# A change to a kernel

A Trainium2 kernel in Tile. Each change is traced through the code before it is run; then its result is given, and at the end why.

## The inputs

From the reference program:

~~~python
D_MODEL = 2048
BATCH = 1
SEQ = 512
DEPTH = 1
GRID_W = 64
CTX_LEN = 256
D_HGRN = 1024
HGRN_HEADS = 8
HGRN_HEAD_DIM = D_HGRN // HGRN_HEADS
CHUNK = 64
D_POOL = 512
POOL_WINDOWS = (2, 4, 8, 16)
POOL_GROUP = D_POOL // len(POOL_WINDOWS)
D_CONV = 512
D_FF = 5632
D_IN = 5 * D_HGRN + D_POOL + 3 * D_CONV
ALPHA = (2 * DEPTH) ** 0.25
BETA = (8 * DEPTH) ** -0.25
EPS = 1e-6
F_MIN = 1e-30
F32 = jnp.float32
kernel_name = 'hybrid_hgrn2_pool_shortconv_dit'
_first_inputs = setup_inputs
_narrow_inputs = setup_inputs
_drawn_inputs = setup_inputs
def setup_inputs(seed: int = 0):
    key = jax.random.key(seed)
    ks = iter(jax.random.split(key, 24))
    def nrm(shape, s):
        return s * jax.random.normal(next(ks), shape, F32)
    D = D_MODEL
    return {
        'x': nrm((BATCH, SEQ, D), 1.0),
        'c': nrm((BATCH, D), 1.0),
        'ctx': nrm((BATCH, CTX_LEN, D), 1.0),
        'c_ctx': nrm((D,), 1.0),
        'w_ada': nrm((DEPTH, D, 6 * D), 0.5 * D ** -0.5),
        'b_ada': nrm((DEPTH, 6 * D), 0.01),
        'w_in': nrm((DEPTH, D, D_IN), D ** -0.5),
        'lb_logits': nrm((2, DEPTH, D_HGRN), 0.5),
        'hgrn_norm_w': 1.0 + nrm((DEPTH, D_HGRN), 0.02),
        'pool_w': nrm((DEPTH, len(POOL_WINDOWS), POOL_GROUP, POOL_GROUP), POOL_GROUP ** -0.5),
        'pool_scale': 1.0 + nrm((DEPTH, D_POOL), 0.1),
        'conv_w': nrm((DEPTH, 3, D_CONV), 3 ** -0.5),
        'w_out': nrm((DEPTH, D, D), BETA * D ** -0.5),
        'ln1_g': 1.0 + nrm((DEPTH, D), 0.02),
        'ln1_b': nrm((DEPTH, D), 0.02),
        'w_up': nrm((DEPTH, D, 2 * D_FF), D ** -0.5),
        'ffn_conv_w': nrm((DEPTH, 3, D_FF), 3 ** -0.5),
        'ffn_conv_b': nrm((DEPTH, D_FF), 0.01),
        'w_down': nrm((DEPTH, D_FF, D), BETA * D_FF ** -0.5),
        'ln2_g': 1.0 + nrm((DEPTH, D), 0.02),
        'ln2_b': nrm((DEPTH, D), 0.02),
    }
def setup_inputs(seed=0):
    import zlib
    import numpy as np
    out = dict(_first_inputs(seed))
    spreads = {}
    factors = {'ctx': 29.852,
     'c_ctx': 8.0,
     'b_ada': 8.0,
     'hgrn_norm_w': 167.369,
     'pool_scale': 30.467,
     'ln1_g': 22.132,
     'ln1_b': 21.603,
     'ffn_conv_b': 200.0,
     'ln2_g': 23.742,
     'ln2_b': 24.108,
     'w_up': 3.088,
     'ffn_conv_w': 3.788,
     'w_down': 3.095}
    for name, (base, spread) in spreads.items():
        noise = np.random.default_rng([zlib.crc32(name.encode()), seed]).standard_normal(out[name].shape)
        drawn = base * np.exp(spread * noise) if base else spread * noise
        out[name] = jnp.asarray(drawn.astype(out[name].dtype))
    for name, factor in factors.items():
        out[name] = (out[name] * factor).astype(out[name].dtype)
    return out
def setup_inputs(seed=0):
    out = dict(_narrow_inputs(seed))
    wider = {'hgrn_norm_w': 3.13, 'pool_scale': 3.13, 'conv_w': 6.85, 'ln2_g': 3.21, 'ln2_b': 3.18}
    for name, times in wider.items():
        mean = out[name].mean()
        out[name] = (mean + times * (out[name] - mean)).astype(out[name].dtype)
    return out
def setup_inputs(seed=0):
    import zlib
    import numpy as np
    out = dict(_drawn_inputs(seed))
    spreads = {}
    factors = {}
    for name, (base, spread) in spreads.items():
        noise = np.random.default_rng([zlib.crc32(name.encode()), seed]).standard_normal(out[name].shape)
        drawn = base * np.exp(spread * noise) if base else spread * noise
        out[name] = jnp.asarray(drawn.astype(out[name].dtype))
    for name, factor in factors.items():
        out[name] = (out[name] * factor).astype(out[name].dtype)
    return out
~~~

## The kernel

This version passes the check below. Parts that the changes do not touch are left out, as marked.

~~~python
from contextlib import ExitStack
import numpy as np
import concourse.bass as bass
import concourse.tile as tile
from concourse import mybir
from concourse.masks import make_identity
F32 = mybir.dt.float32
F32R = mybir.dt.float32r
U8 = mybir.dt.uint8
AF = mybir.ActivationFunctionType
ALU = mybir.AluOpType
PSUM = bass.MemoryType.PSUM
P = 128
D = 2048
KT = D // P
L = 512
LC = 256
NTT = L // P
H = 8
DH = 1024
# ... lines 21 to 36 left out
NB, NU = 4, 2
def vw(ap, dims, off=0):
    return bass.AP(tensor=ap.tensor, offset=ap.offset + off,
                   ap=[list(ap.ap[0])] + [list(d) for d in dims])
def host_constants():
# ... lines 42 to 55 left out
    inv = np.zeros((P, 4, 64), np.float32)
    for g, w in enumerate(POOL_WINDOWS):
        cnt = np.minimum(t + w // 2, 64) - np.maximum(t - w // 2, 0)
        inv[:, g] = (1.0 / cnt.astype(np.float32))[None]
    return {"k_masks": masks, "k_sel": sel, "k_inv": inv}
class Kernel:
    def __init__(self, ctx, tc, I, out):
        self.tc, self.nc, self.I, self.out = tc, tc.nc, I, out
# ... lines 64 to 67 left out
        self.acts = ctx.enter_context(tc.tile_pool(name="acts", bufs=1, side="right"))
        self.dram = ctx.enter_context(tc.tile_pool(name="spill", bufs=1, space=bass.MemoryType.DRAM))
        self.ps = ctx.enter_context(tc.tile_pool(name="ps", bufs=1, space=PSUM))
        self.ahead = 0
    def mmbank(self, name, dt=F32):
        return self.ps.tile([P, 512], dt, name=name, tag="mm", bufs=5)
    def glbank(self, name):
        return self.ps.tile([P, 512], F32, name=name, tag="gl", bufs=3)
    def a2(self, name, dt=F32R, n=512):
        return self.acts.tile([P, n], dt, name=name, tag="a2", bufs=34)
    def wload(self, name, src, n, cols, split=True, lo_engine=None):
        nc = self.nc
        with self.tc.high_priority(offset=self.ahead):
            raw = self.wts.tile([P, n, cols], F32, name=f"wr_{name}", tag="wr", bufs=3)
# ... lines 82 to 84 left out
            hi = self.wts.tile([P, n, cols], F32R, name=f"wh_{name}", tag="wh", bufs=2)
            lo = self.wts.tile([P, n, cols], F32R, name=f"wl_{name}", tag="wl", bufs=2)
            nc.scalar.copy(out=hi, in_=raw)
# ... lines 88 to 90 left out
        mm = self.nc.tensor.matmul
        mm(out=out, lhsT=st[0], rhs=mv[0], start=start, stop=False)
        mm(out=out, lhsT=st[0], rhs=mv[1], start=False, stop=False)
        mm(out=out, lhsT=st[1], rhs=mv[0], start=False, stop=stop)
# ... lines 95 to 109 left out
    def setup(self):
        nc, I, pp = self.nc, self.I, self.persist
# ... lines 112 to 116 left out
        nc.scalar.copy(out=self.ones_r, in_=vw(self.ones[:, :], [[0, 4], [1, 32]]))
# ... lines 118 to 128 left out
        for _, a in parts:
# ... lines 130 to 139 left out
    def setup_columns1(self, pool):
        nc, I, pp = self.nc, self.I, self.persist
# ... lines 142 to 146 left out
        cc = vw(c2, [[1, 2 * KT]])
        sg = pool.tile([P, 2 * KT], F32, name="sg_c")
        nc.scalar.activation(out=sg, in_=cc, func=AF.Sigmoid)
        self.csil = pp.tile([P, 2 * KT], F32, name="csil")
        nc.vector.tensor_tensor(out=self.csil, in0=cc, in1=sg, op=ALU.mult)
# ... lines 152 to 156 left out
        nc, I, pp = self.nc, self.I, self.persist
# ... lines 158 to 164 left out
    def setup_columns3(self, pool):
        nc, I, pp = self.nc, self.I, self.persist
# ... lines 167 to 170 left out
        nc.vector.tensor_copy(out=self.masks, in_=mf)
        self.columns(pool, [("ffn_w0", f(I["ffn_conv_w"][0, 0])), ("ffn_w1", f(I["ffn_conv_w"][0, 1]))], "c")
        self.columns(pool, [("ffn_w2", f(I["ffn_conv_w"][0, 2]))], "d")
        lg = self.cols["lb"]
        e = pp.tile([P, 2 * H], F32, name="lb_e")
        mx = pool.tile([P, 2 * H], F32, name="lb_mx")
# ... lines 177 to 183 stand in the diff
        nc.vector.tensor_tensor(out=pr, in0=e, in1=s, op=ALU.mult)
        self.lb = pp.tile([P, 2 * H], F32, name="lb_lo")
        nc.vector.tensor_tensor(out=self.lb, in0=pr, in1=pr, op=ALU.subtract)
        self.oml = pp.tile([P, 2 * H], F32, name="lb_oml")
        nc.vector.tensor_scalar(out=self.oml, in0=self.lb, scalar1=-1.0, scalar2=1.0,
                                op0=ALU.mult, op1=ALU.add)
    def norm_in(self, src, tiles, rp, name):
        nc = self.nc
        for t, chunks in enumerate(tiles):
            st = rp.tile([P, 4, 6], F32, name=f"st_{name}{t}", tag="st", bufs=2)
            for q, xs in enumerate(chunks):
                nc.vector.bn_stats(out=st[:, q], in_=xs)
            mv = rp.tile([P, 2], F32, name=f"mv_{name}{t}", tag="mv", bufs=2)
            nc.vector.bn_aggr(out=mv, in_=st)
            r = self.rstd(rp, mv[:, 1:2], f"ln_{name}{t}", "ln")
            nmr = rp.tile([P, 1], F32, name=f"nmr_{name}{t}", tag="nmr", bufs=2)
# ... lines 200 to 206 left out
    def load_in(self, xp, rp):
        nc = self.nc
        last = xp.tile([P, NTT, 512], F32, name="x_last", tag="s0", bufs=1)
        self.xn = []
        for t in range(NTT):
            chunks = []
            for j in range(4):
                c = self.a2(f"xn_{t}_{j}", F32) if j < 3 else last[:, t]
                nc.sync.dma_start(out=c, in_=self.I["x"][0, t * P:(t + 1) * P, 512 * j:512 * j + 512])
                chunks.append(c)
            self.xn.append(chunks)
    def place_ctx(self, rp):
        self.cn = []
        for t in range(LC // P):
            self.cn.append([self.a2(f"cn_{t}_{j}", F32) if j < 1 else
                            rp.tile([P, 512], F32, name=f"cn_{t}_{j}", tag="hc", bufs=18) for j in range(4)])
    def ada_first(self, rp, k0, n):
# ... lines 224 to 227 left out
        for q in range(KT // kp):
            pieces = []
            for s in range(2):
                if n == 1:
                    raw = self.a2(f"ada_{k0}_{q}_{s}", F32).rearrange("p (k c) -> p k c", k=kp)
                else:
                    pool, tag = ((self.xp, "k"), (rp, "xn"))[s]
# ... lines 235 to 237 left out
                pieces.append(raw)
# ... lines 239 to 244 left out
        sb = rp.tile([P, nf], F32, name=f"adas_{k0}", tag="adas", bufs=1)
        nc.scalar.copy(out=sb, in_=pa[:, 0:nf])
        pc = self.glbank(f"adac_{k0}")
        for k in range(n):
            nc.tensor.matmul(out=pc[:, 4 * k:4 * k + 4], lhsT=sb[:, k * P:(k + 1) * P], rhs=self.sel[:, 0:4],
                             start=True, stop=True)
        m = self.mods1[:, 4 * k0:4 * (k0 + n)].rearrange("p (k j) -> p k j", j=4)
        pv = pc[:, 0:4 * n].rearrange("p (k j) -> p k j", j=4)
        bc = self.cols["b_ada"]
        nc.vector.tensor_tensor(out=m[:, :, 0:2], in0=pv[:, :, 0:2],
                                in1=vw(bc, [[1, n], [0, 2]], k0), op=ALU.add)
        nc.vector.scalar_tensor_tensor(out=m[:, :, 2:4], in0=pv[:, :, 2:4], scalar=1.0,
                                       in1=vw(bc, [[1, n], [0, 2]], KT + k0), op0=ALU.add, op1=ALU.add)
    def modulate1(self, xp, rp, k0, n):
        nc = self.nc
        m = lambda k, i: self.mods1[:, 4 * k + i:4 * k + i + 1]
        tmp = xp.tile([P, n, L], F32, name=f"tx_{k0}", tag="v", bufs=2)
        for e in range(n):
# ... lines 263 to 265 left out
            for t in range(NTT):
                nc.tensor.transpose(out=pt[:, t * P:(t + 1) * P], in_=self.xn[t][k // 4][:, fs], identity=self.ident)
            nc.vector.tensor_scalar(out=tmp[:, e], in0=pt, scalar1=m(k, 2), scalar2=m(k, 0), op0=ALU.mult, op1=ALU.add)
            h, l = self.a2(f"hxh_{k}"), self.a2(f"hxl_{k}")
            nc.scalar.copy(out=h, in_=tmp[:, e])
            (nc.vector if k0 < 2 else nc.gpsimd).tensor_tensor(out=l, in0=tmp[:, e], in1=h.bitcast(F32), op=ALU.subtract)
            self.hxh.append(h)
            self.hxl.append(l)
    def modulate1_ctx(self, rp, k0, n):
        nc = self.nc
        m = lambda k, i: self.mods1[:, 4 * k + i:4 * k + i + 1]
        tmp = rp.tile([P, n, LC], F32, name=f"tc_{k0}", tag="tc", bufs=1)
        pt = self.glbank(f"cT_{k0}")
        for e in range(n):
# ... lines 280 to 284 left out
            nc.scalar.activation(out=tmp[:, e], in_=ps, func=AF.Identity, scale=m(k, 3), bias=m(k, 1))
        h = rp.tile([P, n, LC], F32R, name=f"hch_{k0}", tag="hc", bufs=18)
        l = rp.tile([P, n, LC], F32R, name=f"hcl_{k0}", tag="hc", bufs=18)
        nc.scalar.copy(out=h, in_=tmp)
        nc.gpsimd.tensor_tensor(out=l, in0=tmp, in1=h.bitcast(F32), op=ALU.subtract)
        for e in range(n):
            self.hch.append(h[:, e])
            self.hcl.append(l[:, e])
    def proj_T(self, banks, wt, kts, hi, lo, first, last, shared=False):
        wh, wl = wt
        for j, k in enumerate(kts):
            for h in range(2):
                self.mm3(banks[h], (wh[:, j, h * P:(h + 1) * P], wl[:, j, h * P:(h + 1) * P]),
                         (hi[k], lo[k]),
                         start=(first and j == 0 and (h == 0 or not shared)),
                         stop=(last and j == len(kts) - 1 and (h == 1 or not shared)))
    def proj_N(self, banks, wt, kts, hi, lo, ntt, first, last):
        wh, wl = wt
        for j, k in enumerate(kts):
            for t in range(ntt):
                tk = slice(t * P, (t + 1) * P)
                self.mm3(banks[t // 2][:, (t % 2) * 256:(t % 2) * 256 + 256],
                         (hi[k][:, tk], lo[k][:, tk]), (wh[:, j, :], wl[:, j, :]),
                         start=(first and j == 0 and t % 2 == 0),
                         stop=(last and j == len(kts) - 1 and t % 2 == 1))
    def ramp(self, xp, rp):
        nc, w = self.nc, self.I["w_in"][0]
# ... lines 312 to 319 stand in the diff
            if first:
                nc.scalar.copy(out=dst, in_=src)
            else:
                nc.vector.tensor_tensor(out=dst, in0=src, in1=dst, op=ALU.add)
        def advance(k_end):
            while ada and ada[0][0] < k_end:
                k0, n = ada.pop(0)
                self.ada_first(rp, k0, n)
# ... lines 328 to 341 stand in the diff
        self.place_ctx(rp)
        for k in range(X_FIRST):
# ... lines 344 to 350 stand in the diff
                    nc.sync.dma_start(out=c, in_=self.I["ctx"][0, t * P:(t + 1) * P, 512 * j:512 * j + 512])
        self.norm_in(self.I["ctx"][0], self.cn, rp, "c")
        self.modulate1_ctx(rp, 0, X_FIRST)
        ada = [(sum(ADA_BLOCKS[:i]), n) for i, n in enumerate(ADA_BLOCKS)]
        ada = [b for b in ada if b[0] >= X_FIRST]
        k0 = 0
        for kb, nk in enumerate(K_BLOCKS):
            nxt = K_BLOCKS[kb + 1] if kb + 1 < len(K_BLOCKS) else 0
            kts = list(range(k0, k0 + nk))
            first = kb == 0
            if not first:
                advance(k0 + nk + nxt)
            self.ahead = 50 if first else AHEAD
            for ty in range(3):
                for p in range(4):
                    n = 4 // nk
# ... lines 367 to 374 stand in the diff
                        put(accV[p], b, first)
                    else:
                        self.proj_T([b[:, 0:LC], b[:, LC:512]], wt, kts, self.hch, self.hcl, True, True, shared=True)
                        put(accC[ty - 1][p], b, first)
            if first:
                advance(nk + nxt)
                self.setup_columns3(rp)
            k0 += nk
        self.S0 = xp.tile([P, 2, H, P], F32, name="S0", tag="s0", bufs=1)
        for p in range(4):
            for d in range(2):
                z = accC[d][p]
                kp = rp.tile([P, 2, 512], F32, name=f"ckp_{d}_{p}", tag="xn", bufs=2)
                k, pr = kp[:, 0], kp[:, 1]
                nc.scalar.activation(out=k, in_=z, func=AF.Sigmoid, scale=-1.0)
                nc.scalar.activation(out=z, in_=z, func=AF.Sigmoid)
                for h in range(2):
                    col = d * H + 2 * p + h
# ... lines 393 to 395 left out
                    if d == 0:
                        nc.vector.tensor_tensor_scan(
                            out=vw(pr, [[-1, LC - 1]], h * LC + LC - 1), data0=vw(z[:, :], [[-1, LC - 1]], h * LC + LC - 1),
                            data1=vw(self.zero[:, :], [[0, LC - 1]]), initial=1.0, op0=ALU.mult, op1=ALU.add)
                        ks = k[:, h * LC:h * LC + LC - 1]
                        nc.vector.tensor_tensor(out=ks, in0=ks, in1=pr[:, h * LC + 1:(h + 1) * LC], op=ALU.mult)
                    else:
                        nc.vector.tensor_tensor_scan(
                            out=pr[:, h * LC:h * LC + LC - 1], data0=z[:, h * LC:h * LC + LC - 1],
                            data1=vw(self.zero[:, :], [[0, LC - 1]]), initial=1.0, op0=ALU.mult, op1=ALU.add)
# ... lines 406 to 409 left out
                    nc.tensor.transpose(out=pt[:, i * P:(i + 1) * P], in_=k[:, i * P:(i + 1) * P], identity=self.ident)
                nc.scalar.copy(out=z, in_=pt)
                pst = self.glbank(f"cst_{d}_{p}")
                for h in range(2):
                    for i in range(2):
                        nc.tensor.matmul(out=pst[:, h * P:(h + 1) * P], lhsT=z[:, (2 * h + i) * P:(2 * h + i + 1) * P],
# ... lines 416 to 422 stand in the diff
                                op0=ALU.mult, op1=ALU.add)
        nc.vector.tensor_scalar(out=s, in0=s, scalar1=F_MIN, scalar2=None, op0=ALU.max)
    def gate_k(self, s, col):
        self.nc.scalar.activation(out=s, in_=s, func=AF.Copy, scale=self.oml[:, col:col + 1])
    def gates(self, zsrc, T, K, d, col):
        nc = self.nc
        nc.scalar.activation(out=K[:, d], in_=zsrc, func=AF.Sigmoid, scale=-1.0)
        nc.scalar.activation(out=T[:, 1 - d], in_=zsrc, func=AF.Sigmoid)
        self.gate_f(T[:, 1 - d], col)
        self.gate_k(K[:, d], col)
    def proj_x(self, name, c0, natural=False):
        w = self.I["w_in"][0]
        b = [self.mmbank(f"px_{name}_{i}") for i in range(2)]
        for q in range(4):
            wt = self.wload(f"x_{name}_{q}", w[512 * q:512 * q + 512, c0:c0 + 256], 4, 256)
            self.background()
            kts = list(range(4 * q, 4 * q + 4))
            if natural:
                self.proj_N(b, wt, kts, self.hxh, self.hxl, NTT, q == 0, q == 3)
# ... lines 442 to 487 stand in the diff
        A3 = A.rearrange("p (c t) -> p c t", c=4)
        Qa, Ka = Q[:, :, :], K[:, :, :]
        T2 = gp.tile([P, 2, L // 2], F32, name=f"T2_{hd}", tag="T2", bufs=2)
        cur, ts_, oth, tso = T[:, :, :], L, T2[:, :, :], L // 2
        n = L
        for li, m in enumerate(LEVELS):
            nb = L // (2 * m)
            kc = gp.tile([P, L], F32, name=f"kc_{hd}_{m}", tag="kc", bufs=2)
            nc.scalar.copy(out=vw(kc[:, :], [[2 * m, nb], [m, 2], [1, m]]),
                           in_=vw(Ka, [[2 * m, nb], [L + m, 2], [1, m]]))
            pl = self.glbank(f"lv_{hd}_{m}")
            for c in range(4):
                nc.tensor.matmul(out=pl[:, c * P:(c + 1) * P], lhsT=kc[:, c * P:(c + 1) * P],
                                 rhs=vw(Qa, [[2 * m, 64 // m], [L + m, 2], [1, m]], c * P), start=True, stop=True)
            if li == 0:
                nc.scalar.copy(out=A, in_=pl)
                kd = gp.tile([P, L], F32, name=f"kd_{hd}", tag="kc", bufs=2)
                nc.gpsimd.tensor_tensor(out=kd, in0=K[:, 0], in1=K[:, 1], op=ALU.add)
                pd = self.glbank(f"dg_{hd}")
                for c in range(4):
                    nc.tensor.matmul(out=pd[:, c * P:(c + 1) * P], lhsT=kd[:, c * P:(c + 1) * P],
                                     rhs=q[:, c * P:(c + 1) * P], start=True, stop=True)
                self.put_masked(A3, pd, 0)
            else:
                self.put_masked(A3, pl, li)
            qv = vw(Qa, [[2 * m, nb], [L + m, 2], [1, m]])
            nc.vector.tensor_tensor(out=qv, in0=qv, in1=vw(cur, [[2, nb], [ts_ - 1, 2], [0, m]], 1), op=ALU.mult)
            kf = vw(Ka, [[2 * m, nb], [1, m]])
            kb = vw(Ka, [[2 * m, nb], [1, m]], L + m)
            nc.gpsimd.tensor_tensor(out=kf, in0=kf, in1=vw(cur, [[2, nb], [0, m]], ts_ + 1), op=ALU.mult)
            nc.gpsimd.tensor_tensor(out=kb, in0=kb, in1=vw(cur, [[2, nb], [0, m]]), op=ALU.mult)
            nc.vector.tensor_tensor(out=vw(oth, [[tso, 2], [1, nb]]), in0=vw(cur, [[ts_, 2], [2, nb]]),
                                    in1=vw(cur, [[ts_, 2], [2, nb]], 1), op=ALU.mult)
# ... lines 521 to 525 left out
        for d in range(2):
            pk = self.glbank(f"kTp_{hd}_{d}")
            for i in range(3):
                nc.tensor.transpose(out=pk[:, i * P:(i + 1) * P], in_=K[:, d, (i + d) * P:(i + d + 1) * P],
                                    identity=self.ident)
            nc.scalar.copy(out=kT[:, d].rearrange("p a b -> p (a b)"), in_=pk[:, 0:3 * P])
            yield
            pu = self.glbank(f"U_{hd}_{d}")
            for i in range(3):
                nc.tensor.matmul(out=pu[:, i * P:(i + 1) * P], lhsT=kT[:, d, i], rhs=V[:, i + d], start=True, stop=True)
# ... lines 536 to 538 left out
            for i in order:
                c = i + d
                nc.vector.scalar_tensor_tensor(out=S[:, d, i], in0=prev, scalar=vw(cur, [[1, 1]], (1 - d) * ts_ + c),
# ... lines 542 to 546 left out
        for c in range(4):
            tk = slice(c * P, (c + 1) * P)
            nc.tensor.matmul(out=po[:, tk], lhsT=A[:, tk], rhs=V[:, c], start=True, stop=False)
            nc.tensor.matmul(out=po[:, tk], lhsT=Q[:, 1, tk], rhs=states[0][c], start=False, stop=False)
            nc.tensor.matmul(out=po[:, tk], lhsT=Q[:, 0, tk], rhs=states[1][c], start=False, stop=True)
        ss = gp.tile([P, 4], F32, name=f"ss_{hd}", tag="ss", bufs=2)
        on = gp.tile([P, L], F32, name=f"on_{hd}", tag="sig", bufs=1)
# ... lines 554 to 564 left out
        o = gp.tile([P, L], F32, name=f"ot_{hd}", tag="o", bufs=16)
        nc.vector.scalar_tensor_tensor(out=o, in0=pt, scalar=self.cols["norm_w"][:, hd:hd + 1], in1=gs,
                                       op0=ALU.mult, op1=ALU.mult)
        self.o[hd] = o
    def put_masked(self, A3, pl, i):
        self.nc.vector.copy_predicated(out=A3, mask=vw(self.masks[:, i], [[0, 4], [1, P]]),
                                       data=pl.rearrange("p (c t) -> p c t", c=4))
    def background(self):
        n, self.bg_calls = self.bg_calls, self.bg_calls + 1
        if self.steps:
            next(self.steps[0], None)
            if n < len(LEVELS) or n >= len(LEVELS) + TAIL_LAG:
                next(self.steps[1], None)
        self.bg_due += 3.0
        while self.bg_due >= 1.0:
            self.bg_due -= 1.0
            next(self.bg, None)
    def ada_rest(self, gp):
        nc, w = self.nc, self.I["w_ada"][0]
# ... lines 584 to 590 stand in the diff
                    rs = self.ada_sum(gp, *done)
                if done is not None and k == 9:
                    self.ada_columns(done[0], rs)
                    if g == 16:
                        return
                if g < 16:
                    raw = gp.tile([P, 512], F32, name=f"a2_{g}_{k}", tag="wa", bufs=6)
                    nc.sync.dma_start(out=raw, in_=w[k * P:(k + 1) * P, c0:c0 + 512])
                    if k == 0:
                        nc.vector.tensor_scalar(out=acc, in0=raw, scalar1=self.csil[:, 0:1], scalar2=None, op0=ALU.mult)
                    else:
                        nc.vector.scalar_tensor_tensor(out=acc, in0=raw, scalar=self.csil[:, k:k + 1], in1=acc,
                                                       op0=ALU.mult, op1=ALU.add)
                    yield
            done = (g, acc)
    def ada_sum(self, gp, g, acc):
        nc = self.nc
        pr = self.glbank(f"a2r_{g}")
        for i in range(4):
            nc.tensor.matmul(out=pr[32 * i:32 * i + 32, 0:P], lhsT=self.ones,
                             rhs=acc[:, i * P:(i + 1) * P], start=True, stop=True)
        rs = gp.tile([P, P], F32, name=f"a2s_{g}", tag="sqr", bufs=1)
        nc.scalar.copy(out=rs, in_=pr[:, 0:P])
        return rs
    def ada_columns(self, g, rs):
        nc = self.nc
        pc = self.glbank(f"a2c_{g}")
        nc.tensor.matmul(out=pc[:, 0:4], lhsT=rs, rhs=self.sel[:, 4:8], start=True, stop=True)
        dst = self.mods2[:, 4 * g:4 * g + 4]
        bc = self.cols["b_ada"][:, 2 * KT + 4 * g:2 * KT + 4 * g + 4]
        if g // 4 == 2:
            nc.vector.scalar_tensor_tensor(out=dst, in0=pc[:, 0:4], scalar=1.0, in1=bc, op0=ALU.add, op1=ALU.add)
        else:
            nc.vector.tensor_tensor(out=dst, in0=pc[:, 0:4], in1=bc, op=ALU.add)
    def row_prepare(self, name, base, j, dg=None):
        nc = self.nc
        if dg is None:
            dg = self.a2(f"dg_{name}_{j}", F32)
        dh, dl = self.a2(f"dh_{name}_{j}"), self.a2(f"dl_{name}_{j}")
# ... lines 630 to 633 left out
        nc.scalar.copy(out=dh, in_=dg)
        nc.vector.tensor_tensor(out=dl, in0=dg, in1=dh.bitcast(F32), op=ALU.subtract)
        return dh, dl
    def row_chunk(self, pool, name, j, parts, tag):
        nc = self.nc
        pb = self.glbank(f"row_{name}_{j}")
        nc.tensor.matmul(out=pb, lhsT=self.ones_r, rhs=parts[0], start=True, stop=False)
        nc.tensor.matmul(out=pb, lhsT=self.ones_r, rhs=parts[1], start=False, stop=True)
# ... lines 642 to 659 stand in the diff
            g = 2 * p + i
            win = POOL_WINDOWS[g]
            W = 64 + win
            pad = gp.tile([P, R, W], F32, name=f"pad_{g}", tag="Q", bufs=2)
            nc.gpsimd.memset(pad, 0.0)
            nc.vector.tensor_copy(out=pad[:, :, win // 2:win // 2 + 64],
                                  in_=b[i].rearrange("p (r t) -> p r t", t=64))
            src, s = pad, 1
            tmp = gp.tile([P, R, W], F32, name=f"win_{g}", tag="Q", bufs=2)
            sums = tmp
            wlen = W
            while s < win:
                wlen -= s
                nc.vector.tensor_tensor(out=sums[:, :, 0:wlen], in0=src[:, :, 0:wlen], in1=src[:, :, s:s + wlen],
# ... lines 674 to 680 stand in the diff
            nc.tensor.matmul(out=py, lhsT=pw[:, g], rhs=dd.rearrange("p r t -> p (r t)"), start=True, stop=True)
            o = gp.tile([P, L], F32, name=f"op_{g}", tag="o", bufs=16)
            nc.scalar.activation(out=o, in_=py, func=AF.Copy, scale=self.cols["pool_scale"][:, g:g + 1])
            self.o[H + g] = o
    def conv(self, gp, p):
        nc = self.nc
# ... lines 687 to 697 stand in the diff
            n = 2 * p + i
            nc.vector.tensor_tensor(out=cg[i], in0=b[i], in1=cg[i], op=ALU.mult)
            y = gp.tile([P, L], F32, name=f"cy_{p}_{i}", tag="o", bufs=16)
            nc.scalar.activation(out=y, in_=cg[i], func=AF.Copy, scale=cw[:, 4 + n:5 + n])
            c3 = cg[i].rearrange("p (r t) -> p r t", t=64)
            y3 = y.rearrange("p (r t) -> p r t", t=64)
            nc.vector.scalar_tensor_tensor(out=y3[:, :, 1:64], in0=c3[:, :, 0:63], scalar=cw[:, n:n + 1],
                                           in1=y3[:, :, 1:64], op0=ALU.mult, op1=ALU.add)
            nc.vector.scalar_tensor_tensor(out=y3[:, :, 0:63], in0=c3[:, :, 1:64], scalar=cw[:, 8 + n:9 + n],
                                           in1=y3[:, :, 0:63], op0=ALU.mult, op1=ALU.add)
            ys.append(y)
        b = self.proj_x(f"cb{p}", base + 256 * p)
        for i in range(2):
            nc.vector.tensor_tensor(out=ys[i], in0=b[i], in1=ys[i], op=ALU.mult)
            self.o[H + 4 + 2 * p + i] = ys[i]
    def split_o(self):
        nc = self.nc
        self.oh, self.ol = [], []
        for k in range(KT):
            h, l = self.a2(f"oh_{k}"), self.a2(f"ol_{k}")
            nc.scalar.copy(out=h, in_=self.o[k])
            nc.vector.tensor_tensor(out=l, in0=self.o[k], in1=h.bitcast(F32), op=ALU.subtract)
            self.oh.append(h)
            self.ol.append(l)
    def out_half(self, cp, hf):
# ... lines 723 to 730 left out
        for j in range(4):
            b = [self.mmbank(f"wo_{hf}_{j}_{i}") for i in range(2)]
            for q in range(8):
# ... lines 734 to 736 left out
                wt = self.wload(f"wo_{hf}_{j}_{q}", w[256 * q:256 * q + 256, 512 * j:512 * j + 512], 2, 512)
                for jj in range(2):
                    k = 2 * q + jj
                    for i, t in enumerate(tts):
                        tk = slice(t * P, (t + 1) * P)
                        self.mm3(b[i], (self.oh[k][:, tk], self.ol[k][:, tk]), (wt[0][:, jj], wt[1][:, jj]),
                                 start=(k == 0), stop=(k == KT - 1))
            g1 = self.row_chunk(cp, f"g1_{hf}", j, parts, ("rb", 1))
            for i, t in enumerate(tts):
                tmp = cp.tile([P, 512], F32, name=f"wt_{hf}_{j}_{i}", tag="rc", bufs=2)
                nc.vector.tensor_tensor(out=tmp, in0=b[i], in1=g1, op=ALU.mult)
                yc = self.y[t][:, j]
                nc.vector.scalar_tensor_tensor(out=yc, in0=yc, scalar=ALPHA, in1=tmp, op0=ALU.mult, op1=ALU.add)
                nc.vector.bn_stats(out=stats[t][:, j], in_=yc)
        return stats
    def norm_mid(self, cp, hx, hf, stats):
        nc, I = self.nc, self.I
# ... lines 754 to 760 left out
        for j in range(4):
            rows = []
            for nm in ("ln1_g", "ln1_b"):
# ... lines 764 to 766 left out
                rows.append(rt)
# ... lines 768 to 778 left out
        for j in (0, 2, 1, 3):
            xns = []
            for t in tts:
# ... lines 782 to 785 left out
                xns.append(xn)
            for kk in range(2):
# ... lines 788 to 793 left out
                tmp = cp.tile([P, 512], F32, name=f"m2_{hf}_{k2}", tag="mt", bufs=10)
                for e in range(2):
                    k = 2 * k2 + e
                    nc.scalar.activation(out=tmp[:, e * 256:(e + 1) * 256], in_=pt[:, e * 256:(e + 1) * 256],
# ... lines 798 to 802 left out
                nc.scalar.copy(out=hh, in_=tmp)
                nc.vector.tensor_tensor(out=hl, in0=tmp, in1=hh.bitcast(F32), op=ALU.subtract)
                self.h2[hf][k2] = (hh, hl)
                raw[k2] = tmp
        return raw
    def combine(self, cp, raw, k2s):
        nc = self.nc
        tt = nc.vector.tensor_tensor
        for k2 in k2s:
# ... lines 812 to 819 left out
            for nm, src in (("S1", a21), ("S3", a11), ("S2", a22), ("S4", a12)):
                h, l = self.a2(f"{nm}h_{k2}"), self.a2(f"{nm}l_{k2}")
                nc.scalar.copy(out=h, in_=src)
# ... lines 823 to 839 left out
    def up_half(self, cp, p, hf):
# ... lines 841 to 854 left out
        for i in range(2):
# ... lines 856 to 860 left out
            nc.scalar.activation(out=s, in_=c, func=AF.Sigmoid)
# ... lines 862 to 864 left out
    def parts(self, ww, name, src, n):
        nc = self.nc
        H = ww.tile([P, 7 * NU * P], F32R, name=f"H_{name}", tag="H", bufs=3)
        Lw = ww.tile([P, 7 * NU * P], F32R, name=f"L_{name}", tag="L", bufs=3)
        nc.scalar.copy(out=H[:, 0:n], in_=src)
        nc.vector.tensor_tensor(out=Lw[:, 0:n], in0=src, in1=H[:, 0:n].bitcast(F32), op=ALU.subtract)
        return H, Lw
    def weights7(self, ww, name, src, c0):
        nc = self.nc
        tt = nc.vector.tensor_tensor
        with self.tc.high_priority(offset=AHEAD):
            W = ww.tile([P, NB, 7, P], F32, name=f"W_{name}", tag="W", bufs=2)
# ... lines 877 to 879 left out
            pair = lambda a, b: vw(W[:, 0, 0, :], [[7 * P, NB], [(b - a) * P, 2], [1, P]], a * P)
# ... lines 881 to 887 left out
    def up_block(self, ww, ep, name, src):
# ... lines 889 to 893 left out
        slot = {1: 2, 2: 0, 3: 1, 4: 6, 5: 4, 6: 5, 7: 3}
        for q in range(8 // NB):
            for u, (H, Lw) in enumerate(self.weights7(ww, f"{name}_{q}", src, q * NB)):
                for pr in (1, 2, 3, 7, 5, 6, 4):
                    for c in range(NU):
# ... lines 899 to 904 left out
                        self.mm3(place[pr], (H[:, ws], Lw[:, ws]), (x[0][:, es], x[1][:, es]),
# ... lines 906 to 909 left out
        two = lambda i, j: vw(Z[:, 0, :], [[(j - i) * 256, 2], [1, 256]], i * 256)
        half = lambda b: b.rearrange("p (a t) -> p a t", a=2)
        nc.scalar.copy(out=a, in_=place[1])
        tt(out=two(0, 4), in0=half(X[1]), in1=vw(a[:, :], [[0, 2], [1, 256]]), op=ALU.add)
        tt(out=Z[:, 5], in0=place[7], in1=Z[:, 4], op=ALU.add)
        tt(out=two(2, 3), in0=vw(X[2][:, :], [[0, 2], [1, 256]]), in1=two(4, 5), op=ALU.add)
        tt(out=two(2, 1), in0=half(X[3]), in1=two(2, 5), op=ALU.add)
        return [Z[:, 2 * i:2 * i + 2].rearrange("p a t -> p (a t)") for i in range(2)]
    def up_pair(self, ww, ep, hx, p):
# ... lines 919 to 921 left out
        for i in range(2):
# ... lines 923 to 926 left out
            nc.scalar.activation(out=s, in_=c, func=AF.Sigmoid)
            nc.vector.tensor_tensor(out=c, in0=c, in1=s, op=ALU.mult)
            cs.append(c)
# ... lines 930 to 934 left out
    def down_load(self, dn):
        nc = self.nc
        self.y, self.g2 = {}, []
        for t in range(NTT):
            self.y[t] = dn.tile([P, 4, 512], F32, name=f"y2_{t}", tag="y", bufs=4)
        for j in range(4):
            r = dn.tile([P, 512], F32, name=f"g2_{j}")
            nc.sync.dma_start(out=r, in_=self.g2_d[0:1, 512 * j:512 * j + 512].broadcast_to((P, 512)))
            self.g2.append(r)
            for t in range(NTT):
                nc.sync.dma_start(out=self.y[t][:, j], in_=self.y_d[t][:, j])
    def load_h(self, dn, f):
        nc = self.nc
        with self.tc.high_priority(offset=AHEAD):
            raw = self.a2(f"hr_{f}", F32)
# ... lines 950 to 953 left out
            else:
                hh, hl = self.a2(f"hh_{f}"), self.a2(f"hl_{f}")
            nc.scalar.copy(out=hh, in_=raw)
            nc.vector.tensor_tensor(out=hl, in0=raw, in1=hh.bitcast(F32), op=ALU.subtract)
            self.h[f] = (hh, hl)
    def acc_y(self, dn, t, j, bank, first):
        nc = self.nc
        tmp = dn.tile([P, 512], F32, name=f"yt_{t}_{j}", tag="yt", bufs=2)
        nc.vector.tensor_tensor(out=tmp, in0=bank, in1=self.g2[j], op=ALU.mult)
        yc = self.y[t][:, j]
        if first:
            nc.vector.scalar_tensor_tensor(out=yc, in0=yc, scalar=ALPHA, in1=tmp, op0=ALU.mult, op1=ALU.add)
        else:
            nc.vector.tensor_tensor(out=yc, in0=yc, in1=tmp, op=ALU.add)
    def weights_down(self, ww, name, pieces):
        nc = self.nc
        with self.tc.high_priority(offset=AHEAD):
            n = sum(m for _, m in pieces)
            W = ww.tile([P, 7, 512], F32, name=f"W_{name}", tag="W", bufs=2)
            o = 0
            for src, m in pieces:
                nc.sync.dma_start(out=W[:, o:o + m], in_=src.rearrange("(k p) c -> p k c", p=P))
                o += m
            out = []
            for a in range(0, n, 3):
                m = min(3, n - a)
                H, Lw = self.parts(ww, f"{name}_{a}", W[:, a:a + m].rearrange("p k c -> p (k c)"), 512 * m)
                out += [(H[:, 512 * i:512 * i + 512], Lw[:, 512 * i:512 * i + 512]) for i in range(m)]
        return out
    def down(self, ww, dn, f0, n, first):
# ... lines 984 to 986 left out
        if first:
            self.down_load(dn)
        for j in range(4):
            banks = self.banks4(f"dn_{f0}_{j}")
            for q0 in range(0, n, 6):
                m = min(6, n - q0)
                r0 = (f0 + q0) * P
                wt = self.weights_down(ww, f"dn_{f0}_{j}_{q0}", [(w[r0:r0 + m * P, 512 * j:512 * j + 512], m)])
                for jj in range(m):
                    f = f0 + q0 + jj
                    for t in range(NTT):
                        tk = slice(t * P, (t + 1) * P)
                        self.mm3(banks[t], (self.h[f][0][:, tk], self.h[f][1][:, tk]), wt[jj],
                                 start=(f == f0), stop=(f == f0 + n - 1))
            for t in range(NTT):
                self.acc_y(dn, t, j, banks[t], first)
    def finish(self, ww, cp, f0, n):
        nc, I, w = self.nc, self.I, self.I["w_down"][0]
# ... lines 1005 to 1007 left out
        wt = self.weights_down(ww, "rs_0", [cols(0), cols(1)])
        with self.tc.high_priority(offset=AHEAD):
            W = ww.tile([P, 7, 512], F32, name="W_rs_1", tag="W", bufs=2)
            R = ww.tile([P, 7, 512], F32R, name="R_rs_1", tag="W", bufs=2)
            for i, j in enumerate((3, 2)):
                nc.sync.dma_start(out=W[:, i * n:(i + 1) * n], in_=cols(j)[0].rearrange("(k p) c -> p k c", p=P))
            nc.scalar.copy(out=R[:, 0:n], in_=W[:, 0:n])
            nc.vector.tensor_tensor(out=R[:, n:2 * n], in0=W[:, 0:n], in1=R[:, 0:n].bitcast(F32), op=ALU.subtract)
            H, Lw = self.parts(ww, "rs_2", W[:, n:2 * n].rearrange("p k c -> p (k c)"), 512 * n)
        res = {(f0 + i, j): wt[j * n + i] for i in range(n) for j in range(2)}
        for i in range(n):
            res[f0 + i, 2] = (H[:, 512 * i:512 * i + 512], Lw[:, 512 * i:512 * i + 512])
            res[f0 + i, 3] = (R[:, i], R[:, n + i])
        rows = {}
        for nm in ("ln2_g", "ln2_b"):
            for j in range(4):
                if j % 2 == 0:
                    rp = cp.tile([P, 2, 512], F32, name=f"{nm}_{j}", tag="hb", bufs=9)
                rt = rp[:, j % 2]
                nc.sync.dma_start(out=rt, in_=I[nm][0:1, 512 * j:512 * j + 512].broadcast_to((P, 512)))
                rows[nm, j] = rt
        for t in range(NTT):
            tk = slice(t * P, (t + 1) * P)
            st = cp.tile([P, 4, 6], F32, name=f"st3_{t}", tag="st", bufs=4)
            for j in range(4):
                bank = self.mmbank(f"fin_{t}_{j}")
# ... lines 1034 to 1043 left out
            pooled = (3, 2, 1) if t < NTT - 1 else (3,)
# ... lines 1045 to 1053 left out
    def run(self):
# ... lines 1055 to 1058 left out
        self.h_d = [self.dram.tile([P, L], F32, name=f"h_d{f}") for f in range(NFF)]
        self.y_d = [self.dram.tile([P, 4, 512], F32, name=f"y_d{t}") for t in range(NTT)]
        self.g2_d = self.dram.tile([1, D], F32, name="g2_d")
        self.y, self.h2, self.S, self.h = {}, ({}, {}), {}, {}
        self.upc = 0
        with tc.tile_pool(name="wts", bufs=1, side="right") as self.wts:
            with tc.tile_pool(name="xp", bufs=1) as xp:
                self.xp = xp
                with tc.tile_pool(name="rp", bufs=1) as rp:
# ... lines 1068 to 1078 stand in the diff
                    self.split_o()
            hctx = ExitStack()
            hx = hctx.enter_context(tc.tile_pool(name="hx", bufs=1))
            with tc.tile_pool(name="cp", bufs=1) as cp:
                st0 = self.out_half(cp, 0)
                self.norm_mid(cp, hx, 0, st0)
# ... lines 1085 to 1092 left out
        with tc.tile_pool(name="ww", bufs=1, side="right") as ww:
            with tc.tile_pool(name="ep", bufs=1) as ep:
# ... lines 1095 to 1097 left out
            with tc.tile_pool(name="dn", bufs=1) as dn:
# ... lines 1099 to 1103 left out
_INS = ['x', 'c', 'ctx', 'c_ctx', 'w_ada', 'b_ada', 'w_in', 'lb_logits', 'hgrn_norm_w', 'pool_w',
# ... lines 1105 to 1109 left out
def kernel(**inputs):
# ... lines 1111 to 1119 left out
    out = nc.dram_tensor("out_0_dram", (1, L, D), F32, kind="ExternalOutput").ap()
# ... lines 1121 to 1124 left out
~~~

## The check

Each version is built for the chip and then run in the instruction-level simulator with its race detector on. The run must end, and the outputs must be finite and agree with the reference within bounds. A version can fail by a data race, a semaphore race, a deadlock, NaN or inf, wrong values, a read of memory that it has not written, or a refusal by the build. The simulator fills memory that was never written with NaN and refuses most reads of bytes that still belong to an earlier tile. Tile gives a tile its slot at its first write; tiles of one tag take their slots in the order in which the code first writes them, while other ready work may be reordered; a deadlock over slots is found when the kernel is built.

## Change 1, to the kernel above

~~~diff
--- before.py
+++ after.py
@@ -177,7 +177,7 @@
         nc.vector.tensor_copy(out=mx, in_=lg)
         nc.vector.tensor_tensor(out=e, in0=lg, in1=mx, op=ALU.subtract)
         nc.scalar.activation(out=e, in_=e, func=AF.Exp)
-        s = pool.tile([P, 2 * H], F32, name="lb_s")
+        s = mx
         nc.vector.tensor_copy(out=s, in_=e)
         nc.vector.reciprocal(out=s, in_=s)
         pr = pool.tile([P, 2 * H], F32, name="lb_p")
@@ -312,8 +312,8 @@
         self.mods1 = rp.tile([P, KT * 4], F32, name="mods1")
         self.hxh, self.hxl, self.hch, self.hcl = [], [], [], []
         self.norm_in(self.I["x"][0], self.xn, rp, "x")
-        T0 = [xp.tile([P, 2, L], F32, name=f"T_{h}", tag="t", bufs=2) for h in range(2)]
-        V0 = xp.tile([P, NTT, 256], F32, name="v_0", tag="v", bufs=2)
+        Tx = [[xp.tile([P, 2, L], F32, name=f"T_{2 * p + h}", tag="t", bufs=4) for h in range(2)] for p in range(2)]
+        Vx = [xp.tile([P, NTT, 256], F32, name=f"v_{p}", tag="vx", bufs=2) for p in range(2)]
         accC = [[rp.tile([P, 512], F32, name=f"accC_{d}_{p}") for p in range(4)] for d in range(2)]
         accV = [rp.tile([P, 512], F32, name=f"accV_{p}") for p in range(4)]
         def put(dst, src, first):
@@ -328,14 +328,15 @@
                 for k in range(k0, k0 + n, 2):
                     self.modulate1(xp, rp, k, min(2, n))
                     self.modulate1_ctx(rp, k, min(2, n))
-        def unit_x(ty, wt, kts, first):
-            b = [self.mmbank(f"rx_{kts[0]}_{ty}_{i}") for i in range(2)]
+        def unit_x(ty, p, wt, kts, first):
+            b = [self.mmbank(f"rx_{kts[0]}_{ty}_{p}_{i}") for i in range(2)]
             if ty == 0:
                 self.proj_N(b, wt, kts, self.hxh, self.hxl, NTT, True, True)
             else:
                 self.proj_T(b, wt, kts, self.hxh, self.hxl, True, True)
             for i in range(2):
-                put(V0[:, 2 * i:2 * i + 2].rearrange("p a b -> p (a b)") if ty == 0 else T0[i][:, 2 - ty], b[i], first)
+                put(Vx[p][:, 2 * i:2 * i + 2].rearrange("p a b -> p (a b)") if ty == 0 else Tx[p][i][:, 2 - ty],
+                    b[i], first)
         def piece(name, ty, p, k0, nk, n=1):
             c0 = DH * (1 + ty) + 256 * p
             return self.wload(f"r{name}_{ty}_{p}", w[k0 * P:(k0 + nk) * P, c0:c0 + 256 * n], nk, 256 * n)
@@ -344,7 +345,7 @@
             self.ada_first(rp, k, 1)
             self.modulate1(xp, rp, k, 1)
             for ty in range(3):
-                unit_x(ty, piece(f"x_{k}", ty, 0, k, 1), [k], k == 0)
+                unit_x(ty, 0, piece(f"x_{k}", ty, 0, k, 1), [k], k == 0)
         with self.tc.high_priority(offset=CTX_AHEAD):
             for t, chunks in enumerate(self.cn):
                 for j, c in enumerate(chunks):
@@ -367,8 +368,8 @@
                     if p % n == 0:
                         wp = piece(f"_{kb}", ty, p, k0, nk, n)
                     wt = [t[:, :, p % n * 256:(p % n + 1) * 256] for t in wp]
-                    if p == 0 and not first:
-                        unit_x(ty, wt, kts, False)
+                    if p == 1 or (p == 0 and not first):
+                        unit_x(ty, p, wt, kts, first)
                     b = self.mmbank(f"rc_{kb}_{ty}_{p}")
                     if ty == 0:
                         self.proj_N([b], wt, kts, self.hch, self.hcl, LC // P, True, True)
@@ -416,7 +417,7 @@
                                          rhs=accV[p][:, i * 256 + h * P:i * 256 + (h + 1) * P],
                                          start=(i == 0), stop=(i == 1))
                 nc.scalar.copy(out=self.S0[:, d, 2 * p:2 * p + 2].rearrange("p a b -> p (a b)"), in_=pst[:, 0:256])
-        return T0, V0
+        return Tx, Vx
     def gate_f(self, s, col):
         nc = self.nc
         nc.vector.tensor_scalar(out=s, in0=s, scalar1=self.oml[:, col:col + 1], scalar2=self.lb[:, col:col + 1],
@@ -442,46 +443,45 @@
             else:
                 self.proj_T(b, wt, kts, self.hxh, self.hxl, q == 0, q == 3)
         return b
-    def heads(self, xp, gp, T0, V0):
-        nc = self.nc
-        for p in range(4):
-            qs, Qs, gs = [], [], []
-            b = self.proj_x(f"q{p}", 256 * p)
+    def pair(self, xp, gp, p, Tx, Vx):
+        nc = self.nc
+        qs, Qs, gs = [], [], []
+        b = self.proj_x(f"q{p}", 256 * p)
+        for h in range(2):
+            sg = gp.tile([P, L], F32, name=f"sq_{p}_{h}", tag="sig", bufs=1)
+            nc.scalar.activation(out=sg, in_=b[h], func=AF.Sigmoid)
+            q = gp.tile([P, L], F32, name=f"q_{p}_{h}", tag="o", bufs=16)
+            nc.vector.tensor_tensor(out=q, in0=b[h], in1=sg, op=ALU.mult)
+            qs.append(q)
+        if p < 2:
+            T, V = Tx[p], Vx[p]
+        else:
+            V = xp.tile([P, NTT, 256], F32, name=f"v_{p}", tag="v", bufs=2)
+            b = self.proj_x(f"v{p}", DH + 256 * p, natural=True)
+            for i in range(2):
+                nc.scalar.copy(out=V[:, 2 * i:2 * i + 2].rearrange("p a b -> p (a b)"), in_=b[i])
+        b = self.proj_x(f"g{p}", 4 * DH + 256 * p)
+        for h in range(2):
+            g = gp.tile([P, L], F32, name=f"g_{p}_{h}", tag="o", bufs=16)
+            nc.scalar.activation(out=g, in_=b[h], func=AF.Sigmoid)
+            nc.vector.tensor_tensor(out=g, in0=b[h], in1=g, op=ALU.mult)
+            gs.append(g)
+        if p >= 2:
+            T = [xp.tile([P, 2, L], F32, name=f"T_{2 * p + h}", tag="t", bufs=4) for h in range(2)]
+        K = [xp.tile([P, 2, L], F32, name=f"K_{2 * p + h}", tag="k", bufs=2) for h in range(2)]
+        for d in range(2):
+            zs = [t[:, 1 - d] for t in T]
+            if p >= 2:
+                zs = self.proj_x(f"f{d}{p}", DH * (2 + d) + 256 * p)
             for h in range(2):
-                sg = gp.tile([P, L], F32, name=f"sq_{p}_{h}", tag="sig", bufs=1)
-                nc.scalar.activation(out=sg, in_=b[h], func=AF.Sigmoid)
-                q = gp.tile([P, L], F32, name=f"q_{p}_{h}", tag="o", bufs=16)
-                nc.vector.tensor_tensor(out=q, in0=b[h], in1=sg, op=ALU.mult)
-                qs.append(q)
-            if p == 0:
-                T, V = T0, V0
-            else:
-                V = xp.tile([P, NTT, 256], F32, name=f"v_{p}", tag="v", bufs=2)
-                b = self.proj_x(f"v{p}", DH + 256 * p, natural=True)
-                for i in range(2):
-                    nc.scalar.copy(out=V[:, 2 * i:2 * i + 2].rearrange("p a b -> p (a b)"), in_=b[i])
-            b = self.proj_x(f"g{p}", 4 * DH + 256 * p)
-            for h in range(2):
-                g = gp.tile([P, L], F32, name=f"g_{p}_{h}", tag="o", bufs=16)
-                nc.scalar.activation(out=g, in_=b[h], func=AF.Sigmoid)
-                nc.vector.tensor_tensor(out=g, in0=b[h], in1=g, op=ALU.mult)
-                gs.append(g)
-            if p > 0:
-                T = [xp.tile([P, 2, L], F32, name=f"T_{2 * p + h}", tag="t", bufs=2) for h in range(2)]
-            K = [xp.tile([P, 2, L], F32, name=f"K_{2 * p + h}", tag="k", bufs=2) for h in range(2)]
-            for d in range(2):
-                zs = [t[:, 1 - d] for t in T]
-                if p > 0:
-                    zs = self.proj_x(f"f{d}{p}", DH * (2 + d) + 256 * p)
-                for h in range(2):
-                    self.gates(zs[h], T[h], K[h], d, d * H + 2 * p + h)
-            for h in range(2):
-                Q = gp.tile([P, 2, L], F32, name=f"Q_{p}_{h}", tag="Q", bufs=2)
-                nc.vector.tensor_tensor(out=Q, in0=vw(qs[h][:, :], [[0, 2], [1, L]]), in1=T[h], op=ALU.mult)
-                Qs.append(Q)
-            self.steps = [self.gla(gp, 2 * p + h, qs[h], Qs[h], K[h], T[h], V[:, :, h * P:(h + 1) * P], gs[h])
-                          for h in range(2)]
-            self.bg_calls = 0
+                self.gates(zs[h], T[h], K[h], d, d * H + 2 * p + h)
+        for h in range(2):
+            Q = gp.tile([P, 2, L], F32, name=f"Q_{p}_{h}", tag="Q", bufs=2)
+            nc.vector.tensor_tensor(out=Q, in0=vw(qs[h][:, :], [[0, 2], [1, L]]), in1=T[h], op=ALU.mult)
+            Qs.append(Q)
+        self.steps = [self.gla(gp, 2 * p + h, qs[h], Qs[h], K[h], T[h], V[:, :, h * P:(h + 1) * P], gs[h])
+                      for h in range(2)]
+        self.bg_calls = 0
     def gla(self, gp, hd, q, Q, K, T, V, gs):
         nc = self.nc
         A = gp.tile([P, L], F32, name=f"A_{hd}", tag="A", bufs=2)
@@ -584,7 +584,7 @@
         done = None
         for g in range(17):
             if g < 16:
-                acc = gp.tile([P, 512], F32, name=f"aacc_{g}", tag="aacc", bufs=2)
+                acc = self.a2(f"aacc_{g}", F32)
                 c0 = 2 * D + 512 * g
             for k in range(KT):
                 if done is not None and k == 5:
@@ -642,18 +642,15 @@
         t = pool.tile([P, 512], F32, name=f"rowt_{name}_{j}", tag=tag[0], bufs=tag[1])
         nc.scalar.copy(out=t, in_=pb)
         return t
-    def local(self, gp):
+    def local_setup(self, gp):
         nc, I = self.nc, self.I
-        pw = gp.tile([P, 4, P], F32, name="pool_w", tag="pw", bufs=1)
+        pc = self.xp.tile([P, NTT, 256], F32, name="pool_c", tag="vx", bufs=2)
+        self.pw = pw = vw(pc[:, 0, :], [[P, 4], [1, P]])
         nc.sync.dma_start(out=pw, in_=I["pool_w"][0].rearrange("g p q -> p g q"))
-        inv = gp.tile([P, 4, 64], F32, name="inv", tag="inv", bufs=1)
+        self.inv = inv = vw(pc[:, 0, :], [[64, 4], [1, 64]], 512)
         nc.sync.dma_start(out=inv, in_=I["k_inv"])
-        self.conv(gp, 0)
-        self.pool(gp, 0, pw, inv)
-        self.pool(gp, 1, pw, inv)
-        self.conv(gp, 1)
-    def pool(self, gp, p, pw, inv):
-        nc = self.nc
+    def pool(self, gp, p):
+        nc, pw, inv = self.nc, self.pw, self.inv
         R = L // 64
         b = self.proj_x(f"pool{p}", 5 * DH + 256 * p)
         for i in range(2):
@@ -674,7 +671,8 @@
                                         op=ALU.add)
                 src = sums
                 s *= 2
-            dd = gp.tile([P, R, 64], F32, name=f"pd_{g}", tag="pd", bufs=2)
+            dt = self.xp.tile([P, NTT, 256], F32, name=f"pd_{g}", tag="v", bufs=2)
+            dd = vw(dt[:, 0, :], [[64, R], [1, 64]])
             nc.vector.tensor_tensor(out=dd, in0=sums[:, :, 0:64], in1=vw(inv[:, g], [[0, R], [1, 64]]), op=ALU.mult)
             nc.vector.tensor_tensor(out=dd, in0=dd, in1=pad[:, :, win // 2:win // 2 + 64], op=ALU.subtract)
             py = self.glbank(f"py_{g}")
@@ -687,11 +685,10 @@
         cw = self.cols["conv_w"]
         base = 5 * DH + 512
         b = self.proj_x(f"cg{p}", base + 512 + 256 * p)
-        cg = []
+        ct = self.xp.tile([P, NTT, 256], F32, name=f"cg_{p}", tag="v", bufs=2)
+        cg = [ct[:, 2 * i:2 * i + 2].rearrange("p a t -> p (a t)") for i in range(2)]
         for i in range(2):
-            t = self.a2(f"cg_{p}_{i}", F32)
-            nc.scalar.copy(out=t, in_=b[i])
-            cg.append(t)
+            nc.scalar.copy(out=cg[i], in_=b[i])
         b = self.proj_x(f"ch{p}", base + 1024 + 256 * p)
         ys = []
         for i in range(2):
@@ -1068,11 +1065,17 @@
                     self.setup_columns1(rp)
                     self.load_in(xp, rp)
                     self.setup_columns2(rp)
-                    T0, V0 = self.ramp(xp, rp)
+                    Tx, Vx = self.ramp(xp, rp)
                 with tc.tile_pool(name="gp", bufs=1) as gp:
                     self.bg, self.bg_due, self.steps, self.bg_calls = self.ada_rest(gp), 0.0, [], 0
-                    self.heads(xp, gp, T0, V0)
-                    self.local(gp)
+                    for p in (0, 2, 3):
+                        self.pair(xp, gp, p, Tx, Vx)
+                    self.local_setup(gp)
+                    self.conv(gp, 0)
+                    self.pair(xp, gp, 1, Tx, Vx)
+                    self.pool(gp, 0)
+                    self.pool(gp, 1)
+                    self.conv(gp, 1)
                     for st in (self.bg, *self.steps):
                         for _ in st:
                             pass
~~~

### Trace

1. Hunks in order.
- `s = mx`: one [128,16] tile in `pool` is dropped.
- `ramp`: `Tx` is four [P,2,512] tiles, xp tag "t", bufs 2→4; `Vx` is two [P,4,256] tiles, new tag "vx", bufs 2.
- `unit_x` gains `p`; destinations are `Vx[p]` and `Tx[p][i][:, 2 - ty]`.
- Ramp loop: `unit_x` also runs for p == 1, with `first` passed on.
- `heads` becomes `pair(p)`; p < 2 skips the v and f projections.
- `acc` moves from "aacc" to a2 (34 slots).
- `pool_c` (tag "vx") holds `pw` and `inv`; `pd_{g}` goes to tag "v"; `cg` becomes one "v" tile.
- `run`: pairs 0, 2, 3, setup, conv 0, pair 1, pool 0, pool 1, conv 1.

2. `s = mx`. `mx` is read by the subtract into `e`, then overwritten by `tensor_copy(out=s, in_=e)` after the Exp on `e`. All readers of the old value come earlier, and the same tile is tracked. `reciprocal` and `pr` then read the new value. Closed.

3. Ramp writes for p = 1. With kb = 0, `first` is True and the p == 1 branch calls `unit_x(ty, 1, wt, kts, True)`, so `put` copies. With kb ≥ 1, `first` is False and it adds. ty 1 writes index 1, ty 2 writes index 0, ty 0 writes all four [.., 256] rows in two halves. Every byte of T_2, T_3 and v_1 is written by copy before the first add. For p = 0 the copy remains at k == 0. The column slice `p % n * 256` is 256 wide, the same slice the context unit uses. Names with `_{p}` stay distinct. Closed.

4. Tag "t". T_0..T_3 fill four slots. Pair 2 writes T_4, T_5; pair 0's tiles are released by then, and T_2, T_3 stay until pair 1. Pair 3 needs T_6, T_7: slots come from a free pool, so T_4, T_5's slots serve. No new T tile is written later. Pair 1 reads `zs = t[:, 1 - d]` into K, then rewrites it in place, as `gates` does for pair 0. Closed.

5. Tags "vx" and "v". `pool_c` is the third "vx" tile and takes v_0's slot, free once pair 0's `gla` ends; v_1 stays. `pw` covers elements 0..511 and `inv` 512..767 of 1024, so no overlap or overrun. In "v", the tiles are tx, v_2, v_3, cg_0, pd_0..pd_3, cg_1. v_3 is held by pair 3's `gla`, while cg_0 takes v_2's slot. pd_0 can use v_3's slot or cg_0's. The `dd` view is 8×64 = 512 contiguous elements, and its rearrange is legal. Closed.

6. a2 count. hxh and hxl hold 32 of 34. Two `acc` tiles fit the other two; the older one is released by `ada_sum` at k == 5 of the next g, before the third is written. `cg` no longer uses a2. `split_o` comes after the drain. Closed.

7. Space. "t" adds 8 KiB and "vx" 8 KiB in xp; gp loses "aacc" 4, "pw" 2, "inv" 1 and "pd" 4 KiB. The rp-phase total cannot be formed from the printed lines.

8. Generator trips. Each `proj_x` calls `background` four times. Pair 0's steps get 5×4 = 20 calls in pair 2; pair 2's get 20 in pair 3; pair 3's get 12 in conv 0 plus 8 in pair 1 (q and g) = 20 before `self.steps` is replaced. That equals the 20 calls every earlier pair had in the passing code. No generator is cut short. K_2's first write comes after all 20. Closed.

9. Pair 1's steps: pool 0 gives 4 calls, pool 1 gives 4, conv 1 gives 12, then the drain. Question: which tiles do the pools need while `gla` of heads 2 and 3 is open? `pad` and `tmp` carry `tag="Q", bufs=2`. Q_1_0 and Q_1_1 hold both slots. Before the change, conv 0 came first, so `pad_0` followed 12 + 4 = 16 calls; now it follows 4.

10. How far is `gla` after 4 calls? `cur` shrinks from 512 columns to the four indexed by `c`; each level halves it, with `nb = L // (2 * m)`, so m = 1..64, seven levels. The end of the level body (521-525) is left out, so its `yield` is not printed. `if n < len(LEVELS) or n >= len(LEVELS) + TAIL_LAG` counts calls against levels, which fits one level per call. Then come a `yield` after each `kT` copy and the last reads, `lhsT=Q[:, 1, tk]` and `lhsT=Q[:, 0, tk]`. On that reading both heads stand at about level 4 of 7, and Q's last readers are emitted in later calls.

11. Does reordering rescue it? `nc.gpsimd.memset(pad, 0.0)` is pad_0's first write and needs a Q slot, so it waits for the release of Q_1_0 or Q_1_1. That release waits for every accessor, including the later levels and the `po` matmuls. Could those run ahead of pool 0? Each later level writes `pl = self.glbank(f"lv_{hd}_{m}")`, tag "gl", and tiles of one tag are first written in code order. Pool 0 writes `py = self.glbank(f"py_{g}")` before those levels appear in the code. py_0's matmul reads `dd`, made from `sums` and `pad`.

12. The chain: pad_0 waits for Q_1_x; Q_1_x waits for the fifth-level lv bank and the `po` bank; those first writes stand behind py_0 in tag "gl"; py_0 waits for `dd`; `dd` waits for pad_0. The three gl buffers do not matter, because the order alone closes the ring. `tmp` also asks for a Q slot within the same pool iteration, so both Q tiles must go before py_0. If levels did not yield, a few calls would reach Q's last readers and the ring would open; the `background` condition argues against that.

13. Tag "o" briefly. At pool 1: 6 head outputs, 2 cy, 2 q, 2 g and 4 op make 16, and q is released after level 0's diagonal matmul. This is no separate ring.

14. Weighing. The ramp, "t", "vx" and a2 changes close. The ring over Q slots and gl order does not depend on timing, and it stops scheduling at build time before any value exists. The remaining doubts are the unprinted `yield` in the level loop and the unformed space total. The forecast is a slot deadlock found at build.

Verdict before the run: it deadlocks (chance of passing: 13 in 100).

### Result

The version deadlocked.

~~~text
DeadlockException: Deadlock detected!
Tile pad_0_8150 (needed by I-8151, InstMemset from kernel.py::661) is waiting for a slot of tag 'Q' of pool 'gp' (bufs=2); all of that tag's slots are held by Q_1_0_7864, Q_1_1_7866.
Tile kc_2_32_8249 (needed by I-8250, InstTensorCopy from kernel.py::496) is waiting for a slot of tag 'kc' of pool 'gp' (bufs=2); all of that tag's slots are held by kc_2_16_8183, kc_3_16_8195.
Tile aacc_15_8703 (needed by I-8706, InstTensorScalarPtr from kernel.py::600) is waiting for a slot of tag 'a2' of pool 'acts' (bufs=34); all of that tag's slots are held by aacc_13_7986, aacc_14_8342, hxh_0_357, hxh_10_1574, hxh_11_1584, hxh_12_2281, hxh_13_2291, hxh_14_2314, hxh_15_2324, hxh_1_678, hxh_2_784, hxh_3_794, hxh_4_1077, hxh_5_1087, hxh_6_1110, hxh_7_1120, hxh_8_1541, hxh_9_1551, hxl_0_358, hxl_10_1575, hxl_11_1585, hxl_12_2282, hxl_13_2292, hxl_14_2315, hxl_15_2325, hxl_1_679, hxl_2_785, hxl_3_795, hxl_4_1078, hxl_5_1088, hxl_6_1111, hxl_7_1121, hxl_8_1542, hxl_9_1552.
Tile a2_15_6_8823 (needed by I-8824, InstDMACopy from kernel.py::598) is waiting for a slot of tag 'wa' of pool 'gp' (bufs=6); all of that tag's slots are held by a2_15_0_8704, a2_15_1_8707, a2_15_2_8710, a2_15_3_8770, a2_15_4_8773, a2_15_5_8783.
Tile px_cg1_1_8446 (needed by I-8484, InstMatmult from kernel.py::92) is waiting for a slot of tag 'mm' of pool 'ps' (bufs=5); all of that tag's slots are held by px_cg1_0_8445, px_pool0_0_7868, px_pool0_1_7869, px_pool1_0_8175, px_pool1_1_8176.
Tile wh_x_cg1_2_8556 (needed by I-8558, InstTensorCopy from kernel.py::87) is waiting for a slot of tag 'wh' of pool 'wts' (bufs=2); all of that tag's slots are held by wh_x_cg1_0_8449, wh_x_cg1_1_8507.
Tile wr_x_ch1_1_8737 (needed by I-8738, InstDMACopy from kernel.py::82) is waiting for a slot of tag 'wr' of pool 'wts' (bufs=3); all of that tag's slots are held by wr_x_cg1_2_8554, wr_x_cg1_3_8627, wr_x_ch1_0_8690.
[cut]
~~~

## Trying a fix

Steps 9 to 12 found it: `pad_0` waits for tag 'Q', held by Q_1_0 and Q_1_1. kc_2_16 and kc_3_16 stay held, which fits stalled level-16 matmuls behind `py_0`. The printed remainder (cut) looks consequent. Moving `conv(gp, 1)` before the pools restores 16 calls.

~~~diff
--- before.py
+++ after.py
@@ -1074,7 +1074,7 @@
                     self.conv(gp, 0)
                     self.pair(xp, gp, 1, Tx, Vx)
+                    self.conv(gp, 1)
                     self.pool(gp, 0)
                     self.pool(gp, 1)
-                    self.conv(gp, 1)
                     for st in (self.bg, *self.steps):
                         for _ in st:
~~~

Conv 1 adds 12 calls before pool 0's 4, the original distance, and `ada_rest` keeps its original phase against the last pair's `gla`. In tag "v", cg_1 can reuse cg_0's slot. In tag "o", op_2 and op_3 follow call 20, after both head outputs, so 16 slots suffice. The unprinted space total and values of the new ramp path remain open, but the order itself should schedule. Chance of passing: 85 in 100.

The patched version passed the check.

The patched version built and passed, so conv 1's 12 calls plus pool 0's 4 suffice, with the unprinted space total included. It was not run on a chip. The patch cures the fault for the check and gives up the change's pool-before-conv 1 order. That both head outputs precede op_2 and op_3 rests on left-out `gla` lines. "Q" keeps two slots, so the distance still matters.

## Why change 1 failed

Two rules decide. The check gives the first: tiles of one tag are first written in code order. The second is that a slot frees only after all of its tile's accessors, which step 11 uses.

The same `tag="Q"` lines stand in the passing kernel. There `self.conv(gp, 0)` ran between the last pair and pool 0, so the last pair's levels were emitted before `py_0` took its place in tag "gl".

On a chip. The build stops while the instructions are being ordered, so no program exists and nothing reaches a chip.

The trace in hindsight. Steps 9 to 12 decided it, and they hold: few calls before `pad_0`, both Q slots held by pair 1, and `py_0` ahead of the later level banks in "gl".

Step 10 rested on the unprinted level `yield`. The result fits one level per call: `kc_2_16` is numbered after `pad_0`, and `kc_2_32` later still. Step 12's aside that a few calls would reach Q's last readers without that yield was a guess that the runs did not test.

The message lists "a2" with 32 hx tiles and two `aacc` tiles, as step 6 counted; its wait here is likely downstream. Step 7's open space total is answered by the patched version, which keeps these pools and passed.

To carry over. When a pipelined stage is moved so that fewer background calls precede a borrower of its tag, count the calls made before the borrower's first write. Then check whether the holder's remaining work needs another tag in which the borrower's consumer stands first.
